# A change to a kernel

A Trainium2 kernel in raw Bass. Each change is traced through the code before it is run; then its result is given, and at the end why.

## The inputs

From the reference program:

~~~python
D_MODEL = 1024
BATCH = 1
SEQ = 4096
DEPTH = 1
DEC_BATCH = 1
DEC_SEQ = 64
PAST_LEN = 512
CHUNK = 64
GROUP_W = D_MODEL // 4
D_MIX = 4 * GROUP_W
N_SPLITS = 11
IN_COLS = N_SPLITS * GROUP_W
CONV_A_W = 3
CONV_B_W = 31
POOL_WINDOWS = (2, 4, 8, 16)
POOL_GROUPS = len(POOL_WINDOWS)
POOL_CH = GROUP_W // POOL_GROUPS
POOL_HIST = max(POOL_WINDOWS) - 1
N_MEM = 256
MEM_HEADS = 4
MEM_HEAD_DIM = GROUP_W // MEM_HEADS
EPS = 1e-6
kernel_name = 'hymba_conv_pool_memory_streaming_encoder'
_drawn_inputs = setup_inputs
def setup_inputs(seed: int = 0) -> dict:
    key = jax.random.key(seed)
    ks = jax.random.split(key, 24)
    f = jnp.float32
    nrm = lambda k, shape, scale: jax.random.normal(k, shape, f) * scale
    return {
        'x_prompt': nrm(ks[0], (BATCH, SEQ, D_MODEL), 1.0),
        'x_sample': nrm(ks[1], (DEC_BATCH, DEC_SEQ, D_MODEL), 1.0),
        'mem_prompt': nrm(ks[2], (BATCH, N_MEM, D_MODEL), 1.0),
        'state_conv_a': nrm(ks[3], (DEPTH, DEC_BATCH, CONV_A_W - 1, GROUP_W), 1.0),
        'state_conv_b': nrm(ks[4], (DEPTH, DEC_BATCH, CONV_B_W - 1, GROUP_W), 1.0),
        'state_pool': nrm(ks[5], (DEPTH, DEC_BATCH, POOL_HIST, GROUP_W), 1.0),
        'cache_mem_k': nrm(ks[6], (DEPTH, DEC_BATCH, N_MEM, MEM_HEADS, MEM_HEAD_DIM), 1.0),
        'cache_mem_v': nrm(ks[7], (DEPTH, DEC_BATCH, N_MEM, MEM_HEADS, MEM_HEAD_DIM), 1.0),
        'norm_g': 1.0 + nrm(ks[8], (DEPTH, D_MODEL), 0.05),
        'w_in': nrm(ks[9], (DEPTH, D_MODEL, IN_COLS), D_MODEL ** -0.5),
        'conv_a_w': nrm(ks[10], (DEPTH, CONV_A_W, GROUP_W), CONV_A_W ** -0.5),
        'conv_b_w': nrm(ks[11], (DEPTH, CONV_B_W, GROUP_W), CONV_B_W ** -0.5),
        'conv_b_bias': nrm(ks[12], (DEPTH, GROUP_W), 0.02),
        'ln_b_g': 1.0 + nrm(ks[13], (DEPTH, GROUP_W), 0.05),
        'ln_b_b': nrm(ks[14], (DEPTH, GROUP_W), 0.02),
        'pool_w': nrm(ks[15], (DEPTH, POOL_GROUPS, POOL_CH, POOL_CH), POOL_CH ** -0.5),
        'pool_bias': nrm(ks[16], (DEPTH, GROUP_W), 0.02),
        'pool_scale': 1.0 + nrm(ks[17], (DEPTH, GROUP_W), 0.1),
        'mem_norm_g': 1.0 + nrm(ks[18], (DEPTH, D_MODEL), 0.05),
        'w_mem_k': nrm(ks[19], (DEPTH, D_MODEL, GROUP_W), D_MODEL ** -0.5),
        'w_mem_v': nrm(ks[20], (DEPTH, D_MODEL, GROUP_W), D_MODEL ** -0.5),
        'w_out': nrm(ks[21], (DEPTH, D_MIX, D_MODEL), D_MIX ** -0.5),
        'final_norm_g': 1.0 + nrm(ks[22], (D_MODEL,), 0.05),
    }
def setup_inputs(seed=0):
    import zlib
    import numpy as np
    out = dict(_drawn_inputs(seed))
    spreads = {}
    factors = {'state_pool': 2.917,
     'conv_b_bias': 8.0,
     'ln_b_g': 5.349,
     'ln_b_b': 21.346,
     'pool_bias': 8.0,
     'state_conv_a': 2.729,
     'cache_mem_k': 3.6,
     'cache_mem_v': 2.778,
     'pool_scale': 3.488}
    for name, (base, spread) in spreads.items():
        noise = np.random.default_rng([zlib.crc32(name.encode()), seed]).standard_normal(out[name].shape)
        drawn = base * np.exp(spread * noise) if base else spread * noise
        out[name] = __import__('jax').numpy.asarray(drawn.astype(out[name].dtype))
    for name, factor in factors.items():
        out[name] = (out[name] * factor).astype(out[name].dtype)
    return out
~~~

## The kernel

This version passes the check below. Parts that the changes do not touch are left out, as marked.

~~~python
from contextlib import ExitStack
import concourse.bass as bass
from concourse import mybir
F32 = mybir.dt.float32
F32R = mybir.dt.float32r
F16 = mybir.dt.float16
BF16 = mybir.dt.bfloat16
I32 = mybir.dt.int32
ACT = mybir.ActivationFunctionType
ALU = mybir.AluOpType
AX = mybir.AxisListType
P = 128
D = 1024
KT = D // P
GW = 256
CT = GW // P
NG = 11
FT = NG * CT
SEQ, SAMPLE = 4096, 64
N = 256
CHUNKS = SEQ // N
LAST = CHUNKS - 1
TA, TB, HP = 3, 31, 15
HA, HB = TA - 1, TB - 1
HEADS, HD, NMEM = 4, 64, 256
PAIRS, MT = HEADS // 2, NMEM // P
WINDOWS = (2, 4, 8, 16)
EPS = 1e-6
HALF = 512
SQ = 32
BLK = D // 4
SPLIT = {"a_b": 0, "a_c": 1, "a_x": 2, "a_g": 3, "b_v": 4, "b_a": 5, "b_g": 6, "c_u": 7, "c_g": 8,
         "x_q": 9, "x_g": 10}
ORDER = ["b_a", "b_v", "x_q", "c_u", "a_c", "a_x", "a_b", "a_g", "b_g", "c_g", "x_g"]
# ... lines 35 to 41 stand in the diff
PIECES = 2 * KT
PIECE = [(half, k + c) for group in (Y_ORDER[:-1], Y_ORDER[-1:]) for half in range(2) for k in group for c in range(CT)]
KEEP_ORDER = [*range(RING, PIECES), *range(RING)]
HALF_AT = [[q for q in range(PIECES) if PIECE[q][0] == half] for half in range(2)]
Z_AT = 6
R_AW, R_BW = 0, TA
R_BIAS, R_LNG, R_LNB, R_PB, R_PS = range(TA + TB, TA + TB + 5)
NR = TA + TB + 5
MAGIC = 0x5F3759DF
NEWTON = 3
RSQRT = 4 + 2 * NEWTON
EXP_MASK = 0x7F800000
G_TOP, W_TOP, INV_SHIFT = 200 << 23, 205 << 23, 24 << 23
P_BITS = 14
V_INV = 35 << 23
TINY = 2.0 ** -86
SCRATCH = 1024
def encoder_program(nc, x_prompt, x_sample, mem_prompt, state_conv_a, state_conv_b, state_pool,
                    cache_mem_k, cache_mem_v, norm_g, w_in, conv_a_w, conv_b_w, conv_b_bias, ln_b_g,
                    ln_b_b, pool_w, pool_bias, pool_scale, mem_norm_g, w_mem_k, w_mem_v, w_out,
# ... lines 62 to 64 left out
    with ctx:
# ... lines 66 to 77 left out
        wo_split = nc.dram_tensor("wo_split", (PIECES, P, 2, HALF), F32).ap()
# ... lines 79 to 99 left out
        with nc.sbuf_tensor("rows", [P, 2 * D], F32) as rows:
            turned = [rows[:, t * D:(t + 1) * D] for t in range(2)]
            raws = [rows[:, b * HALF:(b + 1) * HALF] for b in range(RAW)]
# ... lines 103 to 109 left out
        ya = sb("ya", [P, CT, N])
# ... lines 111 to 167 left out
        wsq_ok, wscl_ok, whi_ok, wlo_ok = (signal(n) for n in ("wsq_ok", "wscl_ok", "whi_ok", "wlo_ok"))
# ... lines 169 to 181 left out
        s_ready, pv_ready, o_piece = signal("s_ready", 2), signal("pv_ready", 2), signal("o_piece", PIECES)
# ... lines 183 to 186 left out
        ac_ok, va_ok, conv_a, ag_ok, ya_ok = signal("ac_ok"), signal("va_ok"), signal("conv_a", 4 * CT), signal("ag_ok"), signal("ya_ok")
# ... lines 188 to 198 left out
        raw_in = [signal(f"raw_in{b}") for b in range(RAW)]
        wo_hi_ok, wo_lo_ok = signal("wo_hi_ok"), signal("wo_lo_ok")
        wo_kept = [signal(f"wo_kept{b}") for b in range(RING)]
        wo_in = [signal(f"wo_in{b}", 16 * PIECES // RING) for b in range(RING)]
# ... lines 203 to 211 left out
        EMPTIED = {"b_a": (sig_ok, 1), "b_v": (glu_ok, 1), "x_q": (q_lo, 1), "c_u": (cu_ok, 1),
                   "a_c": (ac_ok, 1), "a_x": (va_ok, 1), "a_b": (conv_a, 4 * CT), "a_g": (ag_ok, 1),
                   "mix": (mix_ok, 1), "b_g": (bg_ok, 1), "zf": (zt_ok, 1), "c_g": (cg_ok, 1),
                   "x_g": (xg_ok, 1), "zb": (zs_ok, 1)}
        EMPTIED["r0"] = (row_lo_ok, 1)
        EMPTIED |= {f"w{g}": (wscl_ok, 3 * g + 1) for g in range(NG)}
        def emptied(i, name):
# ... lines 219 to 223 left out
            else:
                k = SLOTS.index(name)
                name, j = (SLOTS[k - 3], i) if k >= 3 else (("zf", "zb", "x_g")[k], i - 1)
# ... lines 227 to 251 left out
        def _(sp):
# ... lines 253 to 258 left out
            def load_piece(p):
                half, k = PIECE[KEEP_ORDER[p]]
                sp.dma_start(raws[p % RAW], w_out_v[half, k]).then_inc(raw_in[p % RAW].sem, 16)
            def keep(p):
                sp.wait_ge(wo_lo_ok.sem, p + 1)
                sp.dma_start(wo_split[KEEP_ORDER[p]], ring[:, p % RING].bitcast(F32)).then_inc(wo_kept[p % RING].sem, 16)
# ... lines 265 to 278 left out
            sp.dma_start(ob[:, 1, :], mem_prompt[0, P:2 * P, :]).then_inc(first_in[3].sem, 16)
            load_split(3)
            for k in range(KT):
                load_memory_weights(k)
            sp.wait_ge(zero_ok.sem, 1)
            for g in range(4):
                q = (g % 2) * HD
                sp.dma_start(ya[q:q + HD, 0, (g // 2) * P + q:(g // 2) * P + q + HD], pool_w[0, g]).then_inc(pw_in.sem, 16)
            load_split(4)
            for g in range(5, NG - 2):
                load_split(g)
            sp.dma_start(xb[:, :], x_prompt[0, 2 * P:3 * P, :]).then_inc(x_in[0].sem, 16)
            load_split(NG - 2)
            sp.wait_ge(mt_ready.sem, 4)
            load_split(NG - 1)
            sp.dma_start(gf[:, :], final_norm_g.partition_broadcast(P)).then_inc(gf_in.sem, 16)
            for p in range(RAW):
                sp.wait_ge(kvp.sem, p + 1)
                load_piece(p)
            sp.wait_ge(kv_ok.sem, 2)
            for dst, off in ((new_k, 0), (new_v, GW)):
                sp.dma_start(dst[0, 0].rearrange("(t p) h d -> p t (h d)", p=P), kv[:, :, off:off + GW]).then_inc(kv_in.sem, 16)
            for p in range(RAW, PIECES):
                keep(p - RAW)
                load_piece(p)
            def store_states(k, outs):
                sp.wait_ge(st_ok.sem, 2 * k + 2)
                (a, b, c) = outs
                sp.dma_start(b[0, 0], gx[0:HB, 0:GW]).then_inc(stored_st.sem, 16)
                sp.dma_start(c[0, 0], gx[0:HP, GW:2 * GW]).then_inc(stored_st.sem, 16)
                sp.dma_start(a[0, 0], gx[0:HA, 2 * GW:3 * GW]).then_inc(stored_st.sem, 16)
            def put_out(turned_rows, src, m, kept):
                for q in range(m // SQ):
                    sp.dma_start(turned_rows[:, :, q, :].rearrange("a b x -> b a x"),
                                 src[SQ * q:SQ * (q + 1), :].rearrange("b (a x) -> b a x", x=BLK)).then_inc(kept.sem, 16)
            def take_back(dst, turned_rows, m, landed):
                sp.dma_start(dst[:, 0:m // SQ * BLK], turned_rows[:, :, 0:m // SQ, :].rearrange("a b q x -> (a b) (q x)")
                             if m == P else turned_rows[:, :, 0:m // SQ, :].rearrange("a b q x -> (a b) q x")).then_inc(landed.sem, 16)
            def row_across(i, t, m):
                sp.wait_ge(row_t_ok.sem, row_t_ok.at(i, t + 1 - 2))
                put_out(rows_turned[t], turned[t], m, rows_out[t])
                sp.wait_ge(rows_out[t].sem, rows_out[t].at(i, 16 * (m // SQ) - 64))
                take_back((xb, xp)[t], rows_turned[t], m, rows_in[t])
            def probs_leave(i, p, n):
                sp.wait_ge(p_t_ok.sem, p_t_ok.at(i, p + 1))
                put_out(probs_turned[p], turned_p, min(n, P), probs_out[p])
            def probs_arrive(i, p, n):
                m = min(n, P)
                sp.wait_ge(probs_out[p].sem, probs_out[p].at(i, 16 * (m // SQ)))
                take_back(pt_w[p], probs_turned[p], m, pt_in[p])
            def probs_across(i, p, n):
                probs_leave(i, p, n)
                probs_arrive(i, p, n)
            def residual(i, n, x_here):
                for t, _, m in tiles(n):
                    if not (type(i) is int and i == 0):
                        sp.wait_ge(stored[t].sem, stored[t].at(i, 0))
                    sp.dma_start(ob[0:m, t, :], x_here[t]).then_inc(res_in[t].sem, 16)
            def ring_load(i, q):
                if type(i) is int and i == 0:
                    sp.wait_ge(wo_kept[q % RING].sem, 32)
                sp.wait_ge(o_piece.sem, o_piece.at(i, q - RING + 1))
                sp.dma_start(ring[:, q % RING].bitcast(F32), wo_split[q]).then_inc(wo_in[q % RING].sem, 16)
            def first_sync(x_here, y_here, x_next, x_after):
                probs_leave(0, 0, N)
                for p in range(PIECES - RAW, PIECES):
                    keep(p)
                probs_arrive(0, 0, N)
                probs_across(0, 1, N)
                sp.dma_start(xp, x_next).then_inc(x_in[1].sem, 16)
                sp.wait_ge(wlo_ok.sem, FT)
                residual(0, N, x_here)
                for q in range(RING, PIECES):
                    ring_load(0, q)
                sp.wait_ge(row_lo_ok.sem, 1)
                sp.dma_start(xb[:, :], x_after).then_inc(x_in[0].sem, 16)
                out_rows(0, y_here)
            def out_rows(i, y_here):
                sp.wait_ge(o_ok.sem, o_ok.at(i, 1))
                for t, _, m in tiles(N):
                    sp.dma_start(y_here[t], ob[:, t, :]).then_inc(stored[t].sem, 16)
            def sync_chunk(i, x_here, y_here, x_next, x_after):
                residual(i, N, x_here)
                for q in range(RING):
                    ring_load(i, q)
                for p in range(PAIRS):
                    probs_across(i, p, N)
# ... lines 366 to 368 left out
                for q in range(RING, PIECES - 2):
# ... lines 370 to 372 left out
                for q in range(PIECES - 2, PIECES):
                    ring_load(i, q)
                out_rows(i, y_here)
            def last_chunks(x_here, y_here):
# ... lines 377 to 388 left out
                for q in range(RING, PIECES - 3):
# ... lines 390 to 392 left out
                for q in range(PIECES - 3, PIECES):
# ... lines 394 to 422 left out
        def _(pe):
# ... lines 424 to 434 left out
            def weight_sums(g):
                free = emptied(0, f"w{g}")
                if free:
                    pe.wait_ge(*free)
                _, bank = slot(0, f"w{g}")
                nc.tensor.matmul(bank[:, 0:CT], ones[:, :], tiny[:, :], start=True, stop=False)
                pe.wait_ge(wsq_ok.sem, CT * (g + 1))
                nc.tensor.matmul(bank[:, 0:CT], ones[:, :], w_sq[:, CT * g:CT * g + CT], start=False,
                                 stop=True).then_inc(u_ready.sem, 1)
# ... lines 444 to 482 left out
            def attend(i, n, p):
                if p == 0:
                    if needed(yx_ok.at(i, 0)):
                        pe.wait_ge(yx_ok.sem, yx_ok.at(i, 0))
                    else:
                        pe.wait_ge(v_l.sem, 1)
                    if type(i) is int and i == CHUNKS:
                        pe.wait_ge(v_l.sem, 2)
                last = type(i) is int and i == CHUNKS
                b, t0, nt, m = (0, p, 1, SAMPLE) if last else (p, 0, 2, P)
                pe.wait_ge(pt_in[b].sem, pt_in[b].at(i, 16))
                products = [(va, pa, k) for k in range(MT) for va, pa in ((0, 0), (0, 1), (1, 0))]
                for step, (va, pa, k) in enumerate(products):
                    for h in range(2):
                        d = (2 * p + h) * HD
                        ins = nc.tensor.matmul(ops[h * HD:(h + 1) * HD, p * N:p * N + n].rearrange("d (t i j) -> d t i j", t=nt, j=SQ),
                                               v16[:, va, k, d:d + HD],
                                               pt16[:, b, 0:m // SQ, t0:t0 + nt, h, k, :, pa].rearrange("p i t j -> p t i j"),
                                               start=step == 0, stop=step == len(products) - 1)
                ins.then_inc(pv_ready.sem, 1)
# ... lines 503 to 517 left out
            def mix(i, n):
                free = emptied(i, "mix")
                if free:
                    pe.wait_ge(*free)
                _, bank = slot(i, "mix")
# ... lines 523 to 529 left out
            def z_rows(i, n):
                free = emptied(i, "zf")
                if free:
                    pe.wait_ge(*free)
                _, bank = slot(i, "zf")
# ... lines 535 to 540 left out
            def z_back(i, n):
                free = emptied(i, "zb")
                if free:
                    pe.wait_ge(*free)
                _, bank = slot(i, "zb")
# ... lines 546 to 551 left out
            def out_begin(i, n):
                pe.wait_ge(exp_ok.sem, exp_ok.at(i, 4 if n == N else 2))
                if type(i) is int and i == 0:
                    pe.wait_ge(vscl_ok.sem, 1)
                else:
                    pe.wait_ge(r_ok.sem, r_ok.at(i, 0))
                if type(i) is int and i == CHUNKS:
                    pe.wait_ge(st_ok.sem, 2)
            def out_pieces(i, n, q0, q1):
                last = type(i) is int and i == CHUNKS
                for q in range(q0, q1):
                    half, k = PIECE[q]
                    s = q % RING
                    if k % CT == 0:
                        pe.wait_ge(y_lo_ok.sem, y_lo_ok.at(i, Y_ORDER.index(k) + 1))
                    if type(i) is int and i == 0 and q < RING:
                        pe.wait_ge(wo_lo_ok.sem, PIECES - RING + q + 1)
                    else:
                        pe.wait_ge(wo_in[s].sem, wo_in[s].at(i, 16 * (q // RING)))
                    w = late[s] if last and q >= RING else ring[:, s]
                    for t, t0, m in tiles(n):
                        ins = three((sps, qps)[half][0:m, t, :], y_hi[:, k, t0:t0 + m], y_lo[:, k, t0:t0 + m],
                                    w[:, 0, :], w[:, 1, :], q == HALF_AT[half][0], q == HALF_AT[half][-1])
                    ins.then_inc(o_piece.sem, 1)
            def out_project(i, n):
                out_begin(i, n)
                out_pieces(i, n, 0, Z_AT)
                z_back(i, n)
                out_pieces(i, n, Z_AT, PIECES)
# ... lines 581 to 617 left out
            def first_chunk():
# ... lines 619 to 621 left out
                weight_sums(0)
                transposes(1, ob[:, 1])
                constants()
                weight_sums(1)
                weight_sums(2)
# ... lines 627 to 630 left out
                weight_sums(3)
                project(0, N, "x_q")
                memory_product(0)
                weight_sums(4)
                for k in range(1, 4):
                    memory_product(k)
                weight_sums(5)
                memory_product(4)
                weight_sums(6)
                memory_product(5)
                project(0, N, "c_u")
                memory_product(6)
                weight_sums(7)
                weight_sums(8)
                memory_product(7)
                project(0, N, "a_c")
                keys_t(0)
                value_sum(0)
                project(0, N, "a_x")
                scores(0, N, 0)
# ... lines 651 to 669 stand in the diff
            def states_out(k, n):
                bc, ab = qps[:, 1, :], (qps[:, 0, :], sps[:, 1, :])[k]
                for src, ln, bank, off in ((glu, HB, bc, 0), (cu, HP, bc, GW), (va, HA, ab, 0)):
                    for c in range(CT):
                        ins = nc.tensor.transpose(bank[0:ln, off + c * P:off + (c + 1) * P], src[:, c, n:n + ln], ident[:, :])
                ins.then_inc(stp.sem, 1)
            def states_in():
                pe.wait_ge(kt_l.sem, 2)
                pe.wait_ge(st_in.sem, 48)
                for c in range(CT):
                    for src, ln, off in ((0, HB, 0), (GW, HP, 32), (2 * GW, HA, 64)):
                        ins = nc.tensor.transpose(ops[:, c * P + off:c * P + off + ln],
                                                  st_rows[0:ln, src + c * P:src + (c + 1) * P], ident[0:ln, 0:ln])
                ins.then_inc(stp.sem, 1)
            def chunk_to_z(i, n):
                project(i, n, "b_a")
                project(i, n, "b_v")
                project(i, n, "x_q")
                project(i, n, "c_u")
                scores(i, n, 0)
# ... lines 690 to 692 left out
                project(i, n, "a_b")
                project(i, n, "a_g")
                attend(i, n, 0)
                mix(i, n)
                project(i, n, "b_g")
                project(i, n, "c_g")
                attend(i, n, 1)
                project(i, n, "x_g")
# ... lines 701 to 704 left out
            def last_chunks():
                chunk_to_z(LAST, N)
                out_begin(LAST, N)
                out_pieces(LAST, N, 0, 4)
                value_sum(1)
                keys_t(1)
                out_pieces(LAST, N, 4, Z_AT)
                z_back(LAST, N)
                out_pieces(LAST, N, Z_AT, RING)
# ... lines 714 to 716 left out
                out_pieces(LAST, N, RING, 12)
                project(CHUNKS, SAMPLE, "x_q")
                out_pieces(LAST, N, 12, PIECES)
# ... lines 720 to 726 left out
                project(CHUNKS, SAMPLE, "a_b")
                project(CHUNKS, SAMPLE, "a_g")
                mix(CHUNKS, SAMPLE)
                project(CHUNKS, SAMPLE, "b_g")
                project(CHUNKS, SAMPLE, "c_g")
                project(CHUNKS, SAMPLE, "x_g")
                z_rows(CHUNKS, SAMPLE)
                for p in range(PAIRS):
                    attend(CHUNKS, SAMPLE, p)
                out_begin(CHUNKS, SAMPLE)
                pe.wait_ge(va_ok.sem, va_ok.at(CHUNKS, 1))
                states_out(1, SAMPLE)
                out_pieces(CHUNKS, SAMPLE, 0, Z_AT)
                z_back(CHUNKS, SAMPLE)
                out_pieces(CHUNKS, SAMPLE, Z_AT, PIECES)
# ... lines 742 to 746 left out
        def _(act):
# ... lines 748 to 778 left out
            def row_hi(i, j, t, m):
                act.wait_ge(rows_in[t].sem, rows_in[t].at(i, 16 - 16))
                n_xg, _ = slot(i, "x_g")
                act.wait_ge(u_ready.sem, n_xg)
                for c, src in enumerate(blocks((xb, xp)[t], m)):
                    r0 = t * P + c * SQ
                    ins = nc.scalar.activation(h_hi[:, :, r0:r0 + SQ], src, ACT.Copy)
# ... lines 786 to 793 left out
            def piece_hi(p):
                act.wait_ge(raw_in[p % RAW].sem, 16 * (p // RAW + 1))
                if p < RING:
                    act.wait_ge(kvp.sem, p + 1)
                else:
                    act.wait_ge(wo_kept[p % RING].sem, 16)
                nc.scalar.activation(wo_hi[:, p % RING, :], raws[p % RAW], ACT.Copy).then_inc(wo_hi_ok.sem, 1)
            def w_square(j):
                act.wait_ge(w_in_ok[j // CT].sem, 16 * CT)
                act.wait_ge(gsq_ok.sem, 1)
                if j > 1:
                    act.wait_ge(wsq_ok.sem, j - 1)
                nc.scalar.activation(junkw[j % 2], w_flat(j), ACT.Square, accum_out=w_sq[:, j:j + 1]).then_inc(wsq_ok.sem, 1)
            def w_high(j):
                g = j // CT
                act.wait_ge(wscl_ok.sem, 3 * g + 2)
                if g:
                    act.wait_ge(wlo_ok.sem, CT * g - 1)
                nc.scalar.activation(w_hi[:, j], w_raw(j), ACT.Copy, scale=w_scl[:, j:j + 1]).then_inc(whi_ok.sem, 1)
# ... lines 813 to 815 left out
            def pool_weights_hi():
                act.wait_ge(pw_in.sem, 64)
                nc.scalar.activation(pw_hi[:, :, :], ya[:, 0, :].rearrange("p (c m) -> p c m", c=CT), ACT.Copy).then_inc(pw_ok.sem, 1)
# ... lines 819 to 821 left out
            def exps(i, n, p):
                for t, t0, m in soft(n):
                    s = p * 2 + t
                    act.wait_ge(nmax_ok.sem, nmax_ok.at(i, p + 1))
                    if s >= 2:
                        act.wait_ge(probs_out[0].sem, probs_out[0].at(i, 64))
                    elif type(i) is int and i == 0:
                        act.wait_ge(kv_in.sem, 32)
                        act.wait_ge(v_l.sem, 1)
                    elif type(i) is int and i == CHUNKS:
                        act.wait_ge(v_l.sem, 2)
                        act.wait_ge(kt_l.sem, 2)
                    else:
                        act.wait_ge(row_lo_ok.sem, row_lo_ok.at(i, 0))
                    for h in range(2):
                        ins = nc.scalar.activation(probs[0:m, t, h, :], sps[0:m, h, t * NMEM:(t + 1) * NMEM], ACT.Exp,
                                                   bias=nmax[0:m, s, h:h + 1], scale=1.0,
                                                   accum_out=rsum[0:m, s, h:h + 1])
                    ins.then_inc(exp_ok.sem, 1)
            def probs_hi(i, n, p):
                act.wait_ge(rcp_ok.sem, rcp_ok.at(i, 2 * p + 2))
                if needed(p_t_ok.at(i, p)):
                    act.wait_ge(p_t_ok.sem, p_t_ok.at(i, p))
                for t, t0, m in soft(n):
                    s = p * 2 + t
                    act.wait_ge(exp_ok.sem, exp_ok.at(i, s + 1))
                    for h in range(2):
                        ins = nc.scalar.activation(prow[0:m, t, h, :, 0], probs[0:m, t, h, :], ACT.Copy,
                                                   scale=rcp[0:m, s, h:h + 1])
                    ins.then_inc(p_hi_ok.sem, 1)
            def y_high(i, n, k, src, s):
                act.wait_ge(s.sem, s.at(i, 1))
                if type(i) is int and i == CHUNKS:
                    act.wait_ge(o_piece.sem, o_piece.at(CHUNKS, 0))
                nc.scalar.activation(y_hi[:, k:k + CT, 0:n], src, ACT.Copy).then_inc(y_hi_ok.sem, 1)
# ... lines 857 to 895 left out
            def mixed(i, n):
                act.wait_ge(d_lo.sem, d_lo.at(i, 1))
                u = at(i, "mix")
# ... lines 899 to 902 left out
            def b_gate(i, n):
                act.wait_ge(glu_ok.sem, glu_ok.at(i, 1))
                scaled_out(i, n, "b_g", gate[:, 0, :, 0:n], ACT.Silu, bg_ok)
            def c_gate(i, n):
                act.wait_ge(va_ok.sem, va_ok.at(i, 1))
                scaled_out(i, n, "c_g", gate[:, 1, :, 0:n], ACT.Silu, cg_ok)
            def z_silu(i, n):
                u = at(i, "zb")
# ... lines 911 to 926 left out
            def first_chunk(nxt):
                squares(0, 0, P, rows=ob[:, 0], loaded=first_in[0].sem)
                gain_squares()
                for k in range(0, 2):
                    w_square(k)
                squares(1, 1, P, rows=ob[:, 1], loaded=first_in[1].sem)
                rows_hi(0)
                w_square(2)
                w_high(0)
                w_square(3)
                w_high(1)
                w_square(4)
                rows_hi(1)
                w_square(5)
                w_high(2)
                squares(2, 0, P, rows=ob[:, 0], loaded=first_in[2].sem)
                squares(3, 1, P, rows=ob[:, 1], loaded=first_in[3].sem)
                w_high(3)
                w_high(4)
                w_high(5)
                scaled_out(0, N, "b_a", gate[:, 0, :, 0:N], ACT.Sigmoid, sig_ok)
                constants()
                for k in range(6, 8):
                    w_square(k)
                memory_copy(0)
                memory_copy(1)
                w_high(6)
                pool_weights_hi()
                for k in range(8, 11):
                    w_square(k)
                scaled_out(0, N, "x_q", dq_hi[:, :, 0:N], ACT.Copy, q_hi)
                for k in range(11, 13):
                    w_square(k)
                w_high(7)
                w_square(13)
                w_high(8)
                w_square(14)
                w_square(15)
                for k in range(9, 11):
                    w_high(k)
                for k in range(16, 18):
                    w_square(k)
                w_high(11)
                w_square(18)
                cu_out(0, N)
                w_high(12)
                keys_values()
                w_high(13)
                value_squares(0)
                w_high(14)
                squares(*nxt[0])
                piece_hi(0)
# ... lines 979 to 1019 stand in the diff
                squares(*nxt[1], rows=xp)
                z_silu(0, N)
                y_high(0, N, 2, z[:, :, 0:N], yb_ok)
                next_rows_hi(0)
                next_rows_hi(1)
                out_squares(0, N, nxt[1][0])
            def chunk_to_row(i, nxt):
                if needed(y_lo_ok.at(i, 0)):
                    act.wait_ge(y_lo_ok.sem, y_lo_ok.at(i, 0))
                scaled_out(i, N, "b_a", gate[:, 0, :, 0:N], ACT.Sigmoid, sig_ok)
                squares(*nxt[0], i)
                scaled_out(i, N, "x_q", dq_hi[:, :, 0:N], ACT.Copy, q_hi)
                cu_out(i, N)
                exps(i, N, 0)
                probs_hi(i, N, 0)
                scaled_out(i, N, "a_c", gate[:, 1, :, 0:N], ACT.Copy, ac_ok)
                d_high(i, N)
                exps(i, N, 1)
                probs_hi(i, N, 1)
                scaled_out(i, N, "a_g", gate[:, 2, :, 0:N], ACT.Silu, ag_ok)
# ... lines 1040 to 1043 left out
                y_high(i, N, 0, ya[:, :, 0:N], ya_ok)
            def gates(i, n):
                c_gate(i, n)
                scaled_out(i, n, "x_g", gate[:, 2, :, 0:n], ACT.Silu, xg_ok)
                y_high(i, n, 4, yc[:, :, 0:n], yc_ok)
                y_high(i, n, 6, gate[:, 2, :, 0:n], yx_ok)
            def chunk(i, nxt):
# ... lines 1051 to 1054 left out
                y_high(i, N, 2, z[:, :, 0:N], yb_ok)
                row_hi(i, *nxt[1])
                out_squares(i, N, nxt[1][0])
            def last_chunks(nxt):
# ... lines 1059 to 1066 left out
                y_high(LAST, N, 2, z[:, :, 0:N], yb_ok)
# ... lines 1068 to 1071 left out
                exps(i, n, 0)
                probs_hi(i, n, 0)
# ... lines 1074 to 1076 left out
                scaled_out(i, n, "a_g", gate[:, 2, :, 0:n], ACT.Silu, ag_ok)
                mixed(i, n)
                b_gate(i, n)
                y_high(i, n, 0, ya[:, :, 0:n], ya_ok)
# ... lines 1081 to 1084 left out
                y_high(i, n, 2, z[:, :, 0:n], yb_ok)
# ... lines 1086 to 1093 left out
        def _(dve):
# ... lines 1095 to 1142 left out
            def row_lo(i, j, t, m):
                dve.wait_ge(row_hi_ok.sem, row_hi_ok.at(i, t + 1))
                for c, src in enumerate(blocks((xb, xp)[t], m)):
                    r0 = t * P + c * SQ
                    ins = nc.vector.tensor_tensor(h_lo[:, :, r0:r0 + SQ], src, h_hi[:, :, r0:r0 + SQ], ALU.subtract)
# ... lines 1148 to 1165 left out
            def w_scale(g):
                n, bank = slot(0, f"w{g}")
                o = slice(CT * g, CT * g + CT)
                dve.wait_ge(u_ready.sem, n)
                nc.vector.tensor_scalar(w_exp[:, o].bitcast(I32), bank[:, 0:CT].bitcast(I32), 1, EXP_MASK,
                                        ALU.logical_shift_right, ALU.bitwise_and).then_inc(wscl_ok.sem, 1)
                dve.wait_ge(wscl_ok.sem, 3 * g + 1)
                nc.vector.tensor_scalar(w_scl[:, o].bitcast(I32), w_exp[:, o].bitcast(I32), -1.0, float(W_TOP),
                                        ALU.mult, ALU.add).then_inc(wscl_ok.sem, 1)
                nc.vector.tensor_scalar(inv[:, o].bitcast(I32), w_exp[:, o].bitcast(I32), 1.0, G_INV.bitcast(I32),
                                        ALU.mult, ALU.add).then_inc(wscl_ok.sem, 1)
            def w_low(j):
                g = j // CT
                dve.wait_ge(wscl_ok.sem, 3 * g + 3)
                dve.wait_ge(whi_ok.sem, j + 1)
                if g:
                    dve.wait_ge(wlo_ok.sem, CT * g)
                nc.vector.scalar_tensor_tensor(w_lo[:, j].rearrange("p k c -> p (k c)"), w_flat(j), w_scl[:, j:j + 1],
                                               w_hi[:, j].rearrange("p k c -> p (k c)"),
                                               ALU.mult, ALU.subtract).then_inc(wlo_ok.sem, 1)
# ... lines 1186 to 1188 left out
            def taps(i, n, k0, k1):
                for k in range(k0, k1):
                    for c in range(CT):
                        w = cst[:, c, R_BW + k:R_BW + k + 1]
                        if k == 0:
                            ins = nc.vector.tensor_scalar(z[:, c, 0:n], glu[:, c, k:k + n], w,
                                                          cst[:, c, R_BIAS:R_BIAS + 1], ALU.mult, ALU.add)
                        else:
                            dve.wait_ge(conv_step.sem, conv_step.at(i, 2 * (k - 1) + c + 1))
                            ins = nc.vector.scalar_tensor_tensor(z[:, c, 0:n], glu[:, c, k:k + n], w, z[:, c, 0:n],
                                                                 ALU.mult, ALU.add)
                        ins.then_inc(conv_step.sem, 1)
# ... lines 1201 to 1206 left out
            def softmax_rcp(i, n, p):
                o = (slice(0, min(n, P)), slice(p * 2, (p + 1) * 2))
                dve.wait_ge(exp_ok.sem, exp_ok.at(i, (p + 1) * 2))
                nc.vector.tensor_scalar(rsum[o], rsum[o], 2.0 ** -P_BITS, None, ALU.mult).then_inc(rcp_ok.sem, 1)
                dve.wait_ge(rcp_ok.sem, rcp_ok.at(i, 2 * p + 1))
                nc.vector.reciprocal(rcp[o], rsum[o]).then_inc(rcp_ok.sem, 1)
            def probs_lo(i, n, p):
                dve.wait_ge(rcp_ok.sem, rcp_ok.at(i, 2 * p + 2))
                for t, t0, m in soft(n):
                    s = p * 2 + t
                    dve.wait_ge(p_hi_ok.sem, p_hi_ok.at(i, s + 1))
                    for h in range(2):
                        ins = nc.vector.scalar_tensor_tensor(prow[0:m, t, h, :, 1], probs[0:m, t, h, :],
                                                             rcp[0:m, s, h:h + 1], prow[0:m, t, h, :, 0],
                                                             ALU.mult, ALU.subtract)
                    ins.then_inc(p_lo_ok.sem, 1)
                dve.wait_ge(p_lo_ok.sem, p_lo_ok.at(i, 2 * p + 2))
                turn(turned_p[0:min(n, P), :], prow_w[0:min(n, P), :]).then_inc(p_t_ok.sem, 1)
            def pool_weights_lo():
                dve.wait_ge(pw_ok.sem, 1)
                nc.vector.tensor_tensor(pw_lo[:, :, :], ya[:, 0, :].rearrange("p (c m) -> p c m", c=CT),
# ... lines 1228 to 1273 left out
            def d_low(i, n):
                dve.wait_ge(d_hi.sem, d_hi.at(i, 1))
                nc.vector.tensor_tensor(dq_lo[:, :, 0:n], yc[:, :, 0:n], dq_hi[:, :, 0:n].bitcast(F32), ALU.subtract).then_inc(d_lo.sem, 1)
            def conv_a_taps(i, n):
# ... lines 1278 to 1282 left out
                for k in range(TA):
                    for c in range(CT):
                        w = cst[:, c, R_AW + k:R_AW + k + 1]
                        if k == 0:
                            ins = nc.vector.tensor_scalar(ya[:, c, 0:n], va[:, c, k:k + n], w, None, ALU.mult)
                        else:
                            dve.wait_ge(conv_a.sem, conv_a.at(i, 2 * (k - 1) + c + 1))
                            ins = nc.vector.scalar_tensor_tensor(ya[:, c, 0:n], va[:, c, k:k + n], w, ya[:, c, 0:n],
                                                                 ALU.mult, ALU.add)
                        ins.then_inc(conv_a.sem, 1)
            def ab_out(i, n):
                u = at(i, "a_b")
                for c in range(CT):
                    f = pos("a_b") + c
                    dve.wait_ge(conv_a.sem, conv_a.at(i, 2 * (TA - 1) + c + 1))
                    nc.vector.scalar_tensor_tensor(ya[:, c, 0:n], u[:, c, 0:n], inv[:, f:f + 1],
                                                   ya[:, c, 0:n], ALU.mult, ALU.mult).then_inc(conv_a.sem, 1)
            def ya_out(i, n):
                dve.wait_ge(ag_ok.sem, ag_ok.at(i, 1))
                dve.wait_ge(conv_a.sem, conv_a.at(i, 4 * CT))
                nc.vector.tensor_tensor(ya[:, :, 0:n], ya[:, :, 0:n], gate[:, 2, :, 0:n], ALU.mult).then_inc(ya_ok.sem, 1)
            def z_stats(i, n):
                if needed(zt_ok.at(i, 0)):
                    dve.wait_ge(zt_ok.sem, zt_ok.at(i, 0))
                n_zf, bank = slot(i, "zf")
# ... lines 1308 to 1312 left out
            def yx_out(i, n):
                dve.wait_ge(xg_ok.sem, xg_ok.at(i, 1))
                dve.wait_ge(pv_ready.sem, pv_ready.at(i, 2))
                k = 1 if type(i) is int and i == CHUNKS else 0
                dve.wait_ge(vscl_ok.sem, vscl_ok.at(k, 3))
                nc.vector.scalar_tensor_tensor(gate[:, 2, :, 0:n], ops[:, :].rearrange("p (c n) -> p c n", c=CT)[:, :, 0:n],
                                               V_INVS[k], gate[:, 2, :, 0:n], ALU.mult, ALU.mult).then_inc(yx_ok.sem, 1)
            def z_norm(i, n):
                nt, m0 = len(tiles(n)), min(n, P)
                _, bank = slot(i, "zf")
# ... lines 1323 to 1336 left out
            def first_chunk(nxt):
# ... lines 1338 to 1341 left out
                w_scale(0)
                rows_scale(1, 1, P, gx, ob[:, 1])
                w_low(0)
                rows_lo(0)
                w_scale(1)
                w_low(1)
                rows_lo(1)
                w_scale(2)
                w_low(2)
                rows_rms(2, 0, P)
                w_low(3)
# ... lines 1353 to 1356 left out
                for k in range(4, 6):
                    w_low(k)
# ... lines 1359 to 1361 left out
                taps(0, N, 0, 2)
                w_scale(3)
                taps(0, N, 2, 3)
                taps(0, N, 3, 4)
                taps(0, N, 4, 6)
                w_low(6)
                taps(0, N, 6, 8)
                w_scale(4)
                taps(0, N, 8, 9)
                q_low(0, N)
                taps(0, N, 9, 10)
                for k in range(7, 9):
                    w_low(k)
                w_scale(5)
                taps(0, N, 10, 11)
                pool_weights_lo()
                taps(0, N, 11, 13)
                for k in range(9, 11):
                    w_low(k)
                taps(0, N, 13, 14)
                w_scale(6)
                taps(0, N, 14, 15)
                w_low(11)
                taps(0, N, 15, 16)
                w_scale(7)
                w_low(12)
                taps(0, N, 16, 18)
                for k in range(13, 15):
                    w_low(k)
                taps(0, N, 18, 19)
                taps(0, N, 19, 20)
                keys_lo(0)
                w_scale(8)
                value_scale(0)
                taps(0, N, 20, 21)
                values_lo(0)
# ... lines 1398 to 1428 stand in the diff
                yb_out(0, N)
                rows_scale(*nxt[1], rows=xp)
                next_rows_lo(0)
                next_rows_lo(1)
                add_half(0, N, 0)
                add_half(0, N, 1)
            def chunk_to_yx(i, nxt):
                histories(i)
                normalise(i - 1, N)
                glu_out(i, N)
                taps_free(i)
                rows_rms(*nxt[0])
                taps(i, N, 0, 6)
                q_low(i, N)
                taps(i, N, 6, 11)
                softmax_max(i, N, 0)
                rows_scale(*nxt[0])
                taps(i, N, 11, 12)
                softmax_rcp(i, N, 0)
                taps(i, N, 12, 14)
                probs_lo(i, N, 0)
                taps(i, N, 14, 15)
                pool_diff(i, N)
                taps(i, N, 15, 17)
# ... lines 1453 to 1455 left out
                d_low(i, N)
                ab_out(i, N)
                softmax_rcp(i, N, 1)
                taps(i, N, 17, 19)
                probs_lo(i, N, 1)
                taps(i, N, 19, TB)
# ... lines 1462 to 1468 left out
                yx_out(i, N)
# ... lines 1470 to 1486 left out
            def last_chunks(nxt):
# ... lines 1488 to 1498 left out
                taps(i, n, 0, 16)
                q_low(i, n)
                taps(i, n, 16, 21)
                add_half(LAST, N, 0)
                taps(i, n, 21, 24)
                add_half(LAST, N, 1)
                taps(i, n, 24, 26)
                softmax_max(i, n, 0)
                pool_diff(i, n)
                taps(i, n, 26, 29)
                softmax_rcp(i, n, 0)
                va_out(i, n)
                probs_lo(i, n, 0)
                d_low(i, n)
                conv_a_taps(i, n)
                ab_out(i, n)
                taps(i, n, 29, TB)
# ... lines 1516 to 1518 left out
                yx_out(i, n)
# ... lines 1520 to 1568 left out
            nc.vector.memset(ya[:, 0, :], 0.0).then_inc(zero_ok.sem, 1)
# ... lines 1570 to 1589 left out
        def _(pool):
# ... lines 1591 to 1594 left out
            def piece_lo(p):
                pool.wait_ge(wo_hi_ok.sem, p + 1)
                nc.gpsimd.tensor_tensor(wo_lo[:, p % RING, :], raws[p % RAW], wo_hi[:, p % RING, :].bitcast(F32),
                                        ALU.subtract).then_inc(wo_lo_ok.sem, 1)
# ... lines 1599 to 1602 left out
                pool.wait_ge(cu_ok.sem, cu_ok.at(i, 1))
                nc.gpsimd.tensor_tensor(sa[:, :, 0:S2 + n], cu[:, :, 1:HP + n], cu[:, :, 0:HP + n - 1], ALU.add).then_inc(win_ok.sem, 1)
                pool.wait_ge(win_ok.sem, win_ok.at(i, 1))
                nc.gpsimd.tensor_tensor(sb_[:, :, 0:S4 + n], sa[:, :, 2:S2 + n], sa[:, :, 0:S2 + n - 2], ALU.add).then_inc(win_ok.sem, 1)
                pool.wait_ge(win_ok.sem, win_ok.at(i, 2))
                nc.gpsimd.tensor_tensor(sa[:, 1, 6:S2 + n], sb_[:, 1, 4:S4 + n], sb_[:, 1, 0:S4 + n - 4], ALU.add).then_inc(win_ok.sem, 1)
                pool.wait_ge(win_ok.sem, win_ok.at(i, 3))
                r = slice(HD, P)
                last = nc.gpsimd.tensor_tensor(sb_[r, 1, S4:S4 + n], sa[r, 1, S2:S2 + n], sa[r, 1, S2 - 8:S2 + n - 8], ALU.add)
                if first:
                    last.then_inc(ramp_s.sem, 1)
                    pool.wait_ge(ramp_s.sem, 5)
                    nc.gpsimd.tensor_tensor(sa[0:HD, :, S2:S2 + 16], sa[0:HD, :, S2:S2 + 16], ramp[0:HD], ALU.mult)
                    last = nc.gpsimd.tensor_tensor(sb_[r, :, S4:S4 + 16], sb_[r, :, S4:S4 + 16], ramp[r], ALU.mult)
                last.then_inc(win_ok.sem, 1)
                pool.wait_ge(win_ok.sem, win_ok.at(i, 4))
            def yc_out(i, n):
                pool.wait_ge(cg_ok.sem, cg_ok.at(i, 1))
                pool.wait_ge(mix_ok.sem, mix_ok.at(i, 1))
                nc.gpsimd.tensor_tensor(yc[:, :, 0:n], yc[:, :, 0:n], gate[:, 1, :, 0:n], ALU.mult).then_inc(yc_ok.sem, 1)
# ... lines 1623 to 1632 stand in the diff
            def chunk(i, n):
                windows(i, n)
                y_low(i, n, 0, ya[:, :, 0:n], 0)
                yc_out(i, n)
                y_low(i, n, 4, yc[:, :, 0:n], 1)
                y_low(i, n, 6, gate[:, 2, :, 0:n], 2)
                y_low(i, n, 2, z[:, :, 0:n], 3)
            nc.gpsimd.memset(ident[:, :], 0.0).then_inc(ident_ok.sem, 1)
            nc.gpsimd.memset(ones[:, :], 1.0)
            pool.wait_ge(ident_ok.sem, 1)
            nc.gpsimd.affine_select(out=ident[:, :], in_=ident[:, :], compare_op=ALU.not_equal, fill=1.0, base=0,
                                    pattern=[[-1, P]], channel_multiplier=1).then_inc(ident_ok.sem, 1)
            nc.gpsimd.iota(iramp[:, :, :], [[0, CT], [1, 16]], base=1,
                           channel_multiplier=0).then_inc(ramp_s.sem, 1)
            pool.wait_ge(ramp_s.sem, 1)
            nc.gpsimd.tensor_copy(ramp[:, :, :], iramp[:, :, :]).then_inc(ramp_s.sem, 1)
            first_chunk()
            with pool.Fori(1, LAST) as i:
                chunk(i, N)
            chunk(LAST, N)
# ... lines 1653 to 1673 left out
~~~

## The check

Each version is built for the chip and then run in the instruction-level simulator with its race detector on. The run must end, and the outputs must be finite and agree with the reference within bounds. A version can fail by a data race, a semaphore race, a deadlock, NaN or inf, wrong values, a read of memory that it has not written, or a refusal by the build. The simulator fills memory that was never written with NaN and refuses most reads of bytes that still belong to an earlier tile.

## Change 1, to the kernel above

~~~diff
--- before.py
+++ after.py
@@ -35,7 +35,7 @@
 SLOTS = ["b_a", "b_v", "x_q", "c_u", "a_c", "a_x", "a_b", "a_g", "mix", "b_g", "c_g", "x_g", "zf",
          "zb"]
 FIRST = ["w0", "w1", "w2", "b_a", "b_v", "w3", "x_q", "w4", "w5", "w6", "c_u", "w7", "w8", "a_c", "a_x",
-         "w9", "a_b", "a_g", "b_g", "w10", "c_g", "mix", "x_g", "zf", "zb", "r0", "r1", "r2", "r3"]
+         "w9", "a_b", "a_g", "w10", "b_g", "c_g", "mix", "x_g", "zf", "zb", "r0", "r1", "r2", "r3"]
 NFIRST = len(FIRST)
 RAW, RING = 4, 8
 Y_ORDER = [0, 4, 6, 2]
@@ -651,19 +651,20 @@
                 weight_sums(9)
                 project(0, N, "a_b")
                 project(0, N, "a_g")
+                weight_sums(10)
                 scores(0, N, 1)
                 project(0, N, "b_g")
-                weight_sums(10)
                 project(0, N, "c_g")
-                attend(0, N, 0)
                 mix(0, N)
                 project(0, N, "x_g")
+                attend(0, N, 0)
+                out_begin(0, N)
+                out_pieces(0, N, 0, 4)
+                attend(0, N, 1)
+                out_pieces(0, N, 4, Z_AT)
                 z_rows(0, N)
-                attend(0, N, 1)
-                out_begin(0, N)
-                out_pieces(0, N, 0, Z_AT)
+                out_pieces(0, N, Z_AT, PIECES - 2 * CT)
                 z_back(0, N)
-                out_pieces(0, N, Z_AT, PIECES - 2 * CT)
                 next_rows(0, xb)
                 out_pieces(0, N, PIECES - 2 * CT, PIECES)
                 next_rows(1, xp)
@@ -979,41 +980,43 @@
                 keys_hi(0)
                 values_hi(0)
                 w_square(19)
-                piece_hi(1)
+                act.wait_ge(wsq_ok.sem, 20)
+                w_square(20)
+                w_square(21)
                 scaled_out(0, N, "a_c", gate[:, 1, :, 0:N], ACT.Copy, ac_ok)
                 w_high(15)
-                for k in range(2, 5):
-                    piece_hi(k)
+                piece_hi(1)
                 w_high(16)
+                piece_hi(2)
+                w_high(17)
+                piece_hi(3)
+                exps(0, N, 0)
+                w_high(18)
+                piece_hi(4)
+                w_high(19)
                 piece_hi(5)
-                exps(0, N, 0)
-                for k in range(6, 8):
-                    piece_hi(k)
-                w_high(17)
-                piece_hi(8)
-                w_high(18)
-                piece_hi(9)
-                w_square(20)
-                piece_hi(10)
-                w_square(21)
-                piece_hi(11)
+                probs_hi(0, N, 0)
+                w_high(20)
+                piece_hi(6)
+                w_high(21)
                 d_high(0, N)
-                probs_hi(0, N, 0)
-                piece_hi(12)
-                w_high(19)
-                for k in range(13, 15):
+                for k in range(7, 9):
                     piece_hi(k)
                 act.wait_ge(wsq_ok.sem, FT)
                 scaled_out(0, N, "a_g", gate[:, 2, :, 0:N], ACT.Silu, ag_ok)
-                piece_hi(15)
                 exps(0, N, 1)
-                for k in range(20, 22):
-                    w_high(k)
+                for k in range(9, 11):
+                    piece_hi(k)
                 probs_hi(0, N, 1)
+                for k in range(11, 13):
+                    piece_hi(k)
                 b_gate(0, N)
+                y_high(0, N, 0, ya[:, :, 0:N], ya_ok)
+                piece_hi(13)
+                c_gate(0, N)
                 mixed(0, N)
-                y_high(0, N, 0, ya[:, :, 0:N], ya_ok)
-                c_gate(0, N)
+                for k in range(14, 16):
+                    piece_hi(k)
                 scaled_out(0, N, "x_g", gate[:, 2, :, 0:N], ACT.Silu, xg_ok)
                 y_high(0, N, 4, yc[:, :, 0:N], yc_ok)
                 y_high(0, N, 6, gate[:, 2, :, 0:N], yx_ok)
@@ -1398,31 +1401,28 @@
                 va_out(0, N)
                 softmax_max(0, N, 0)
                 w_low(15)
-                taps(0, N, 21, 22)
+                w_scale(9)
+                w_low(16)
                 pool_diff(0, N)
-                w_low(16)
-                w_scale(9)
+                w_low(17)
                 softmax_rcp(0, N, 0)
+                w_scale(10)
                 conv_a_taps(0, N)
-                taps(0, N, 22, 23)
-                w_low(17)
+                probs_lo(0, N, 0)
                 ab_out(0, N)
-                probs_lo(0, N, 0)
+                for k in range(18, 20):
+                    w_low(k)
+                d_low(0, N)
                 softmax_max(0, N, 1)
-                w_low(18)
-                taps(0, N, 23, 24)
-                w_low(19)
-                taps(0, N, 24, 25)
                 ya_out(0, N)
-                d_low(0, N)
-                w_scale(10)
-                softmax_rcp(0, N, 1)
                 for k in range(20, 22):
                     w_low(k)
+                softmax_rcp(0, N, 1)
+                taps(0, N, 21, 23)
                 probs_lo(0, N, 1)
-                taps(0, N, 25, 31)
+                taps(0, N, 23, 31)
+                yx_out(0, N)
                 z_stats(0, N)
-                yx_out(0, N)
                 z_norm(0, N)
                 both_rms(nxt[0][0])
                 rows_scale(*nxt[0], after=2)
@@ -1623,10 +1623,13 @@
                 pool.wait_ge(yc_ok.sem, yc_ok.at(i, 1))
             def first_chunk():
                 windows(0, N)
-                for k in range(0, 16):
+                for k in range(0, 13):
                     piece_lo(k)
                 y_low(0, N, 0, ya[:, :, 0:N], 0)
+                piece_lo(13)
                 yc_out(0, N)
+                for k in range(14, 16):
+                    piece_lo(k)
                 y_low(0, N, 4, yc[:, :, 0:N], 1)
                 y_low(0, N, 6, gate[:, 2, :, 0:N], 2)
                 y_low(0, N, 2, z[:, :, 0:N], 3)
~~~

### Trace

1. Hunks in the diff's order.
- `FIRST`: `w10` moves from after `b_g` to before it, changing the rotating PSUM slots of `w10` and `b_g` in chunk 0.
- PE `first_chunk`: `weight_sums(10)` goes ahead of `scores(0, N, 1)`. `attend(0, N, 0)` goes after `mix` and `x_g`. The first output pieces go between the two attends, and `z_back` goes after piece 11. Touches `sps`, `qps`, `ops`, the slots, `pt_in`, `exp_ok`, `y_lo_ok`.
- ACT `first_chunk`: `w_square(20)` and `w_square(21)` move up behind a new wait `wsq_ok >= 20`. The `piece_hi` calls are spread later. Touches `wo_hi_ok`, `wo_kept`, `raw_in`, `junkw`, `probs`.
- DVE `first_chunk`: `w_scale`, `w_low`, taps, softmax steps, `d_low` and `yx_out` are reordered.
- Pool `first_chunk`: pieces 13 to 15 are interleaved with `y_low` and `yc_out`.

2. Slots. Indices in the new `FIRST` are `w9` 15, `a_b` 16, `a_g` 17, `w10` 18, `b_g` 19, `c_g` 20, `mix` 21, `x_g` 22, `zf` 23, `zb` 24. The PE issues `a_b`, `a_g`, `weight_sums(10)`, `b_g`, `c_g`, `mix`, `x_g`, `z_rows`, `z_back`. This is the list's order, so the slot count and the issue order agree. The chunk-0 branch of `emptied` is left out. If it steps back three as the printed branch does, `w10` follows `w9` (`wscl_ok` 28), `b_g` follows `a_b` (`conv_a`) and `c_g` follows `a_g` (`ag_ok`), and `EMPTIED` names a signal for each.

3. PE output pieces. `PIECE` with `Y_ORDER = [0, 4, 6, 2]` gives piece 0..5 = half 0, k 0,1,4,5,6,7; pieces 6..11 = half 1 with the same k; pieces 12..15 = k 2,3 in both halves. Can pieces 0..3 run before `attend(0, N, 1)`? They need `y_lo_ok` 1 and 2 (ya and yc), not yx. Pieces 4 and 5 need k = 6, the third, and come after the second attend. They write `sps`, and `out_begin` waits `exp_ok.at(i, 4)`, so both exps have read it. Pieces 6..11 need no z. `z_back` still precedes piece 12. This closes on `pe.wait_ge(y_lo_ok.sem, y_lo_ok.at(i, Y_ORDER.index(k) + 1))`.

4. ACT squares. `w_square(19)` is followed by a wait for `wsq_ok` 20, which is its own increment, then 20 and 21. `w_square(j)` needs `w_in_ok[10]` from `load_split(NG - 1)`, which SP issues before the piece loop after `mt_ready` 4. No dependence on a later ACT instruction is printed there.

5. ACT `w_high` against DVE `w_low`. `w_high(18)` needs `wscl_ok` 29 and `wlo_ok` 17: `w_scale(9)` and `w_low(16)` stand early on DVE, before `softmax_rcp`. `w_high(20)` needs `wscl_ok` 32 and `wlo_ok` 19, so `w_scale(10)` and `w_low(18)`. Between those on DVE stand `conv_a_taps`, `probs_lo(0, N, 0)` and `ab_out`. `probs_lo` needs `p_hi_ok` 2 from `probs_hi(0, N, 0)`, which ACT issues before `w_high(20)`. `w_low(18)` needs `whi_ok` 19, also earlier. `w_low(19)` needs `whi_ok` 20 from `w_high(19)`, earlier. `d_low` needs `d_high`, which stands after `w_high(21)`, whose `wlo_ok` 19 is already given. No cycle.

6. ACT `piece_hi` and the SP piece loop. The new ACT order has `piece_hi(0)` through `piece_hi(8)` before `exps(0, N, 1)`, and `piece_hi(9)` first after it. For `piece_hi(8)`: `wo_kept[0] >= 16` comes from `keep(0)`, and `raw_in[0] >= 48` from `load_piece(8)`, issued after `keep(4)`, which needs `piece_lo(4)`. Those are met.

7. Can `exps(0, N, 1)` start? With n = 256 and p = 1, s = 2 + t, so s is 2 and then 3, and the branch taken is `if s >= 2: act.wait_ge(probs_out[0].sem, probs_out[0].at(i, 64))`. For i = 0 that asks for one complete departure of pair 0: `put_out` over m = 128 issues m // SQ = 4 DMAs, each adding 16, which is 64. The same 64 is awaited by `probs_arrive(0, 0, N)`.

8. Who issues those four DMAs? `probs_leave(0, 0, N)`, the first line of `first_sync` on SP. `first_sync` is defined after the top-level loop of the same SP function:
`for p in range(RAW, PIECES): keep(p - RAW); load_piece(p)`.
Any call of it therefore emits its instructions after the loop's. The loop runs p = 4..15, so `keep(0)` to `keep(11)`. Each begins with `sp.wait_ge(wo_lo_ok.sem, p + 1)`; the last asks for `wo_lo_ok` 12.

9. Trips. p = 4: `keep(0)` wants 1, given by `piece_lo(0)`. p = 12: `keep(8)` wants 9, given by `piece_lo(8)` after `wo_hi_ok` 9 from `piece_hi(8)`. p = 13: `keep(9)` wants 10. On Pool, `piece_lo(9)` waits `wo_hi_ok >= 10`, and the tenth increment is that of `piece_hi(9)`. On ACT, `piece_hi(9)` stands after `exps(0, N, 1)`.

10. The cycle is therefore: ACT at `exps(0, N, 1)` waits `probs_out[0] >= 64`; SP, which must send those DMAs, waits at `keep(9)` for `wo_lo_ok >= 10`; Pool waits in `piece_lo(9)` for `wo_hi_ok >= 10`; ACT would give that only after the exps. In the earlier order all sixteen `piece_hi` calls preceded `exps(0, N, 1)`, so `keep(0..11)` could drain and `probs_leave` could be reached. Could the DVE side rescue it? `p_t_ok` 1 from `probs_lo(0, N, 0)` is given, but SP never gets as far as waiting for it. No timing choice breaks the loop, since each wait sits in its own engine's program order.

11. Remaining places. `keep(12..15)` precede `probs_arrive(0, 0, N)` on SP, so `attend(0, N, 0)` depends on `piece_lo(15)`, after `yc_out` and hence `mix_ok`. Moving `mix` ahead of `attend` on the PE avoids a second cycle. Pool's `y_low` for k = 0 before `piece_lo(13)` agrees with ACT, where `y_high(0, N, 0, ...)` precedes `piece_hi(13)`. `yc_out` needs `c_gate` and `mixed`, both ahead of `piece_hi(14)`. `yx_out` ahead of `z_stats` needs `pv_ready` 2 and `xg_ok`; the PE reaches `attend(0, N, 1)` before `z_rows`, which agrees.

12. Weighing. The slots, the weight chain and the PE order close on printed waits. The wait of `exps(0, N, 1)` does not: it is three-sided and certain on every schedule, in chunk 0, before any of the moved output pieces executes. No earlier race was found on the printed lines. The forecast is that ACT, SP and Pool stop for good, with the other engines then stopping behind them.

Verdict before the run: it deadlocks (chance of passing: 3 in 100).

### Result

The version deadlocked.

~~~text
DeadlockException: Deadlock detected!
simulate(): machine quiescent with 21 timeline(s) still parked — deadlock:
  core 0 I-1210: parked on SemWait { wait: SyncWait { sync_type: semaphore, id: 183, ant_name: Some("bg_ok"), wait_mode: sem_ge_imm, wait_value: Some(1), wait_reg: None }, receive_overhead_ns: 12 }
  core 0 I-152: parked on SemWait { wait: SyncWait { sync_type: semaphore, id: 222, ant_name: Some("wo_lo_ok"), wait_mode: sem_ge_imm, wait_value: Some(10), wait_reg: None }, receive_overhead_ns: 0 }
  core 0 I-3928: parked on SemWait { wait: SyncWait { sync_type: semaphore, id: 208, ant_name: Some("probs_out0"), wait_mode: sem_ge_imm, wait_value: Some(64), wait_reg: None }, receive_overhead_ns: 8 }
  core 0 I-4792: parked on SemWait { wait: SyncWait { sync_type: semaphore, id: 201, ant_name: Some("exp_ok"), wait_mode: sem_ge_imm, wait_value: Some(4), wait_reg: None }, receive_overhead_ns: 7 }
[cut]
~~~

## Trying a fix

Steps 7 to 10 already found this fault: I-3928 waits for `probs_out0` at 64 and I-152 for `wo_lo_ok` at 10, the `keep(9)` wait. The top-level loop ends at `keep(11)`, so a repair must put `piece_hi(9)`, `piece_hi(10)` and `piece_hi(11)` before `exps(0, N, 1)`; moving only `piece_hi(9)` falls short.

~~~diff
--- before.py
+++ after.py
@@ -1005,10 +1005,9 @@
                 act.wait_ge(wsq_ok.sem, FT)
                 scaled_out(0, N, "a_g", gate[:, 2, :, 0:N], ACT.Silu, ag_ok)
+                for k in range(9, 12):
+                    piece_hi(k)
                 exps(0, N, 1)
-                for k in range(9, 11):
-                    piece_hi(k)
                 probs_hi(0, N, 1)
-                for k in range(11, 13):
-                    piece_hi(k)
+                piece_hi(12)
                 b_gate(0, N)
                 y_high(0, N, 0, ya[:, :, 0:N], ya_ok)
~~~

Pool can now give `wo_lo_ok` 12 without the second softmax, so SP leaves its loop and `probs_leave(0, 0, N)` supplies the 64. Pieces 9 to 11 need only `keep(5)` to `keep(7)` and earlier copies. Pieces 12 to 15 are awaited only before `probs_arrive(0, 0, N)`, after departure, and PE issues `mix` before `attend`. The counts stay equal. The remaining risk is an overlap of buffers declared in left-out lines, such as `junkw`, or another hidden wait. Chance of passing: 76 in 100.

The patched version passed the check.

The run confirms that the exchange closes with pieces 9 to 11 ahead of `exps(0, N, 1)`; the patched version was not run on a chip. The patch cures the fault and gives up deferring those three pieces. "a repair must put" is too strong: SP could also send `probs_leave` earlier. "awaited only before `probs_arrive(0, 0, N)`" is false: the PE waits on `wo_lo_ok` 13 to 16 for output pieces 4 to 7.

## Why change 1 failed

The deciding rule is in the code: an engine runs its instructions in program order, and a DMA that SP issues after a wait leaves only once that wait is met. So what the `keep` waits ahead of `probs_leave(0, 0, N)` count must not stand behind the ACT wait that needs this departure. A chip would hang as well, since the waits cannot be satisfied; the Trainium skill's page "Debugging Trainium Hangs" names unsatisfiable semaphore waits as a cause.

The trace in hindsight. Steps 7 to 10 decided it, and they hold. The slot mapping of step 2 rested on the left-out branch of `emptied`. The printed `bg_ok` 1 fits it: three places before `x_g` (22) is `b_g` (19), so the PE is likely stopped there. The trace named no second fault, and the patched version showed none, with the order of the PE, DVE and Pool as change 1 left it.

To carry over. When work is moved behind a wait on one engine's queue, follow that wait to the queue that satisfies it, and check that nothing issued earlier there needs the moved work, counting loop trips against the semaphore thresholds.
